# Transformer block: feed-forward, windowed and MoBA attention, second feed-forward

A Trainium2 kernel in raw Bass, and a series of changes to it. Each change is traced through the code, then its result is given.

The kernel runs five instruction streams, one per engine, ordered only by counting semaphores. SP streams 158 weight panels of 128 columns or rows through a ring of four slots; ACT rounds each into `w_hi`, DVE writes the remainder into `w_lo`, and PE multiplies with three passes over the hi and lo parts. PE accumulates in the eight PSUM banks of `ps`, and ACT and DVE evacuate them under counters such as `panel_used`, `y_done` and `xT_in_psum`. Between stages, `norms` interleaves the post-norm, the residual add, the next pre-norm and the evacuation of the transposes for four token tiles, with Pool turning sums of squares into inverse RMS values. Attention walks 16 units per pass, with `turn` lagging `scores` by two units and `values` by three.

## The inputs

The reference program's inputs, by name, type and shape:

~~~text
x: float32 [1, 512, 1024]
ffn1_pre_g: float32 [1, 1024]
ffn1_w_gate: float32 [1, 1024, 2816]
ffn1_w_up: float32 [1, 1024, 2816]
ffn1_w_down: float32 [1, 2816, 1024]
ffn1_post_g: float32 [1, 1024]
mix_pre_g: float32 [1, 1024]
w_in: float32 [1, 1024, 2304]
rel_bias: float32 [32, 16]
moba_out_g: float32 [1, 512]
swa_sinks: float32 [1, 8]
swa_out_g: float32 [1, 512]
w_out: float32 [1, 1024, 1024]
mix_post_g: float32 [1, 1024]
ffn2_pre_g: float32 [1, 1024]
ffn2_w_gate: float32 [1, 1024, 2816]
ffn2_w_up: float32 [1, 1024, 2816]
ffn2_w_down: float32 [1, 2816, 1024]
ffn2_post_g: float32 [1, 1024]
~~~

## The kernel

This version passes the check below. Parts that the changes do not touch are left out, as marked.

~~~python
import math
from contextlib import ExitStack
import numpy as np
import concourse.bass as bass
from concourse import mybir
ALU = mybir.AluOpType
ACT = mybir.ActivationFunctionType
F32 = mybir.dt.float32
F32R = mybir.dt.float32r
BF16 = mybir.dt.bfloat16
P = 128
D = 1024
T = 512
F = 2816
KD = D // P
NT = T // P
NF = F // P
HD = 64
W_MOBA = 512
W_SWA = 512
BUCKETS = 32
MAX_DISTANCE = 128
WINDOW = 128
EPS = 1e-6
NEG = -1e30
BIG = 3.0e38
SCALE = HD ** -0.5
RING = 4
UP1 = 0
DOWN1 = UP1 + 2 * NF
IN = DOWN1 + NF
OUT = IN + 18
UP2 = OUT + D // P
DOWN2 = UP2 + 2 * NF
PANELS = DOWN2 + NF
LEAD = 2
PAIRS = 4
UNITS = 16
DRAIN = 3
AT_SQUARE, AT_NORMALISE, AT_TURN, AT_SPLIT = (11, 12, 13, 14), (12, 14, 15, 16), (14, 16, 17, 18), (14, 17, 18, 19)
SPLIT_AT = (1, 5, 9, 13)
LAST_SPLIT_AT = (1, 3, 5, 8)
TAB = 640
def bucket_ranges():
    exact = BUCKETS // 2
    def bucket(n):
        if n < exact:
            return n
        large = exact + int(np.float32(np.log(np.float32(n) / np.float32(exact)) / np.float32(math.log(MAX_DISTANCE / exact)))
                            * np.float32(BUCKETS - exact))
        return min(large, BUCKETS - 1)
    of = [bucket(n) for n in range(T)]
    return [(of.index(b), T - of[::-1].index(b)) for b in range(BUCKETS)]
def build(nc, x, ffn1_pre_g, ffn1_w_gate, ffn1_w_up, ffn1_w_down, ffn1_post_g, mix_pre_g, w_in, rel_bias,
# ... lines 55 to 57 left out
    with ctx:
        def sb(name, shape, dt=F32, scope=ctx):
            return scope.enter_context(nc.sbuf_tensor(name, shape, dt))
        def sem(name):
            return ctx.enter_context(nc.semaphore(name))
        ps = ctx.enter_context(nc.psum_tensor("ps", [P, 8, 512], F32))
# ... lines 64 to 111 left out
        PITCH = 24 * TAB
        scratch = nc.dram_tensor("bias_rows", (P * PITCH,), F32, kind="Internal").ap()
# ... lines 114 to 120 left out
        hs_hi_ready, hs_lo_ready = sem("hs_hi_ready"), sem("hs_lo_ready")
        y_done, ssy_done, rsy_done = sem("y_done"), sem("ssy_done"), sem("rsy_done")
        branch_done, x_ready = sem("branch_done"), sem("x_ready")
        ssx_done, rsx_done, xn_ready = sem("ssx_done"), sem("rsx_done"), sem("xn_ready")
        xT_in_psum, xT_hi_ready, xT_lo_ready = sem("xT_in_psum"), sem("xT_hi_ready"), sem("xT_lo_ready")
        const_ready, pool_step, ident_ready = sem("const_ready"), sem("pool_step"), sem("ident_ready")
        ms_done = sem("ms_done")
        rows_ready, rows_stored = sem("rows_ready"), sem("rows_stored")
        nsink_ready = sem("nsink_ready")
        ks_ready, vs_ready, vT_ready, turned_values = sem("ks_ready"), sem("vs_ready"), sem("vT_ready"), sem("turned_values")
        qs_ready, qm_ready, km_ready, vm_ready = sem("qs_ready"), sem("qm_ready"), sem("km_ready"), sem("vm_ready")
        bias_s_loaded, bias_m_loaded, sink_ready = sem("bias_s_loaded"), sem("bias_m_loaded"), sem("sink_ready")
        scores_done, logits_done, exp_done = sem("scores_done"), sem("logits_done"), sem("exp_done")
        pT_in_psum, pT_by_act, pT_by_dve = sem("pT_in_psum"), sem("pT_by_act"), sem("pT_by_dve")
        pv_done, rinv_done, att_done = sem("pv_done"), sem("rinv_done"), sem("att_done")
        ssa_done, rsa_done, an_ready = sem("ssa_done"), sem("rsa_done"), sem("an_ready")
        aT_in_psum, aT_hi_ready, aT_lo_ready = sem("aT_in_psum"), sem("aT_hi_ready"), sem("aT_lo_ready")
        out_stored = sem("out_stored")
        dve_held = sem("dve_held")
        def bank2(tok):
            return ps[:, 2 * tok:2 * tok + 2, :].rearrange("p b n -> p (b n)")
        def att_cols(h):
            return slice(W_MOBA, D) if h < NT else slice(0, W_MOBA)
        def att_bank(h):
            return 1 if h < NT else 6 + h % 2
        def unit(k):
            win, e, qt = k < 8, k // 4 % 2, k % 4
            return win, e, qt, list(range(max(qt - 1, 0), qt + 1)) if win else list(range(qt + 1))
        def lagging(i, k, lag):
            return (i, k - lag) if k >= lag else (i - 1, k - lag + UNITS)
        def has_lagging(k, lag, first):
            return k - lag < UNITS and (k >= lag or not first)
        def wait_loaded(eng, c, i=0):
            n = c // RING + i + 1
            if c % RING == 0 and c >= IN:
                n = n + (c // RING + i - IN // RING if c < UP2 else UP2 // RING - 1 - IN // RING)
            eng.wait_ge(raw_loaded[c % RING], 16 * n)
        def wait_split(eng, c, i=0):
            eng.wait_ge(hi_ready, c + 4 * i + 1)
            eng.wait_ge(lo_ready, c + 4 * i + 1)
        def stationary_weights(c):
            return [w[:, c % RING, :].rearrange("p (k f) -> p k f", f=P) for w in (w_hi, w_lo)]
        block = ctx.enter_context(nc.Block())
        def hold_here(eng, counter):
            eng.sem_inc(counter, 1)
        @block.sync
        def _(sp):
            def load_x(t):
                sp.dma_start(xres[:, t, :], x[0, t * P:(t + 1) * P, :]).then_inc(x_loaded[t], 16)
            def wait_free(c, i):
                sp.wait_ge(lo_ready, c + 4 * i - RING + 1)
            def column_panel(c, i, w, col, free=True):
                if free:
                    wait_free(c, i)
                sp.dma_start(raw[:, c % RING, :].rearrange("p (k f) -> p k f", f=P),
                             w[0, :, bass.ds(col, P)].rearrange("(k p) f -> p k f", p=P)) \
                    .then_inc(raw_loaded[c % RING], 16)
            def row_panel(c, i, w, row):
                wait_free(c, i)
                parts = 2 if c % RING == 0 and IN <= c < UP2 else 1
                for n in range(parts):
                    cols = slice(n * (D // parts), (n + 1) * (D // parts))
                    sp.dma_start(raw[:, c % RING, cols], w[0, bass.ds(row, P), cols]).then_inc(raw_loaded[c % RING], 16)
            def up_panels(base, w_gate, w_up):
                if base == 0:
                    for j in range(RING):
                        load_x(j)
                        if j % 2 == 0:
                            continue
                        for p in (j - 1, j):
                            column_panel(p, 0, (w_gate, w_up)[p % 2], p // 2 * P, free=False)
                with sp.Fori(1 if base == 0 else 0, NF // 2) as i:
                    for j in range(RING):
                        column_panel(base + j, i, (w_gate, w_up)[j % 2], (2 * i + j // 2) * P)
            def down_panels(base, w):
                for d in range(2):
                    row_panel(base + d, 0, w, d * P)
                with sp.Fori(0, (NF - 2) // RING) as i:
                    for j in range(RING):
                        row_panel(base + 2 + j, i, w, (2 + 4 * i + j) * P)
# ... lines 201 to 219 left out
            for t in range(NT):
                sp.wait_ge(x_ready, 9 + t)
                sp.dma_start(out[0, t * P:(t + 1) * P, :], xres[:, t, :]).then_inc(out_stored, 16)
            sp.wait_ge(out_stored, 16 * NT)
        @block.gpsimd
        def _(pool):
            def gain(dst, src, done, c0=0, n=D):
                pool.dma_start(dst[:, c0:c0 + n], src.to_broadcast([P, n])).then_inc(done, 16)
# ... lines 228 to 234 left out
            def inverse_rms(ss, ms, rs, done, scale):
                eps = EPS * (4 if scale == 4.0 / D else 1)
                nc.gpsimd.tensor_scalar(ms, ss, scale, eps, ALU.mult, ALU.add).then_inc(ms_done, 1)
                n_ms[0] += 1
                pool.wait_ge(ms_done, n_ms[0])
                nc.gpsimd.tensor_tensor(rs, ms, expo[:, 0:ms.shape[1]], ALU.pow).then_inc(done, 1)
            def pre(n):
                pool.wait_ge(ssx_done, n + 1)
                inverse_rms(ssx[:, n:n + 1], msx[:, n:n + 1], rsx[:, n:n + 1], rsx_done, 1.0 / D)
            def of_att(h):
                pool.wait_ge(ssa_done, h + 1)
                inverse_rms(ssa[:, h:h + 1], msa[:, h:h + 1], rsa[:, h:h + 1], rsa_done, 1.0 / W_MOBA)
            def post(m, scale):
                pool.wait_ge(ssy_done, m + 1)
                inverse_rms(ssy[:, m:m + 1], msy[:, m:m + 1], rsy[:, m:m + 1], rsy_done, scale)
            for t in range(NT):
# ... lines 251 to 259 left out
            pool.wait_ge(small_loaded, 48)
            nc.gpsimd.tensor_scalar(nsink[:, :], sinks[:, :], -1.0, None, ALU.mult).then_inc(nsink_ready, 1)
            for b, (first, end) in enumerate(bucket_ranges()):
                nc.gpsimd.tensor_copy(rows[:, :, T - end:T - first],
# ... lines 264 to 274 left out
            for t in range(NT):
                post(t, 4.0 / D)
                pre(4 + t)
            pool.wait_ge(branch_done, 4)
            gain(g_b, mix_post_g, gain_b)
            pool.wait_ge(xn_ready, 8)
# ... lines 281 to 298 left out
            def two_rows(offset, pitch, n):
                return skewed[:, bass.ds(offset, 2 * pitch)].rearrange("q (e r) -> q e r", e=2)[:, :, 0:n]
# ... lines 301 to 311 left out
        def _(pe):
            def three_passes(dst, a, b, start, stop):
                nc.tensor.matmul(dst, a[0], b[0], start=start, stop=False)
                nc.tensor.matmul(dst, a[0], b[1], start=False, stop=False)
                return nc.tensor.matmul(dst, a[1], b[0], start=False, stop=stop)
            def columns_product(c, bank, ks=range(KD), tokens=slice(0, T)):
                w = stationary_weights(c)
                for k in ks:
                    last = three_passes(ps[:, bank, tokens], [v[:, k, :] for v in w],
                                        [xT_hi[:, k, tokens], xT_lo[:, k, tokens]], k == 0, k == KD - 1)
                return last
            def first_panels(c, banks, n):
                for half in range(2):
                    pe.wait_ge(xT_hi_ready, 2 * (n + 2 * half + 2))
                    pe.wait_ge(xT_lo_ready, 2 * (n + 2 * half + 2))
                    for j in range(RING):
                        if half == 0:
                            wait_split(pe, c + j)
                        last = columns_product(c + j, banks[j], tokens=slice(T // 2 * half, T // 2 * (half + 1)))
                        if half == 1:
                            last.then_inc(panel_used, 1)
                        elif j in (0, 2):
                            transposes(n + 2 + j // 2)
            def up_tile(base, i, t):
                before = 0 if base == UP1 else NF
                pe.wait_ge(h_done, before + 2 * i + t - 1)
                for side in range(2):
                    wait_split(pe, base + 2 * t + side, i)
                    columns_product(base + 2 * t + side, 2 * side + t).then_inc(panel_used, 1)
            def up(base, n):
                first_panels(base, (0, 2, 1, 3), n)
                with pe.Fori(1, NF // 2) as i:
                    for t in range(2):
                        up_tile(base, i, t)
            def row_products(c, act_hi, act_lo, tok, start, stop, halves=(0, 1)):
                lhs = [act_hi[:, tok * P:(tok + 1) * P], act_lo[:, tok * P:(tok + 1) * P]]
                for half in halves:
                    cols = slice(512 * half, 512 * half + 512)
                    last = three_passes(ps[:, 2 * tok + half, :], lhs,
                                        [w_hi[:, c % RING, cols], w_lo[:, c % RING, cols]], start, stop)
                return last
            def down_panel(base, d, i=0, start=False):
                c = base + d
                wait_split(pe, c, i)
                n = (0 if base == DOWN1 else NF) + d + 4 * i + 1
                pe.wait_ge(hs_hi_ready, n)
                pe.wait_ge(hs_lo_ready, n)
                for tok in (2, 3, 0, 1):
                    if start and tok == 0:
                        pe.wait_ge(h_done, NF if base == DOWN1 else 2 * NF)
                    last = row_products(c, hs_hi[:, d % RING, :], hs_lo[:, d % RING, :], tok, start, False)
                last.then_inc(panel_used, 1)
            def transposes(n):
                tok = n % NT
                pe.wait_ge(xn_ready, n + 1)
                for k in range(KD):
                    last = nc.tensor.transpose(ps[:, 2 * tok + k // 4, k % 4 * P:(k % 4 + 1) * P],
                                               xn[:, n % 2, k * P:(k + 1) * P], ident[:, :])
                last.then_inc(xT_in_psum, 1)
            def last_rows(c0, acts, chain, staged=None):
                for tok in range(NT):
                    for j in range(RING):
                        if tok == 0:
                            wait_split(pe, c0 + j)
                            if staged is not None:
                                pe.wait_ge(hs_hi_ready, staged + j + 1)
                                pe.wait_ge(hs_lo_ready, staged + j + 1)
                        a_hi, a_lo = acts(j)
                        last = row_products(c0 + j, a_hi, a_lo, tok, False, j == RING - 1)
                        if tok == NT - 1:
                            last.then_inc(panel_used, 1)
                        elif j == RING - 1:
                            last.then_inc(y_done, 1)
                        if chain is not None and tok >= 2 and j == 1:
                            transposes(chain + tok - 2)
            def down(base, chain):
                for d in range(2):
                    down_panel(base, d, start=d == 0)
                with pe.Fori(0, (NF - 2) // RING - 1) as i:
                    for j in range(RING):
                        down_panel(base, 2 + j, i)
                d0 = NF - RING
                last_rows(base + d0, lambda j: (hs_hi[:, (d0 + j) % RING, :], hs_lo[:, (d0 + j) % RING, :]), chain,
                          (0 if base == DOWN1 else NF) + d0)
            pe.wait_ge(ident_ready, 1)
            for t in range(2):
                transposes(t)
            up(UP1, 0)
            down(DOWN1, 4)
            def values_to_tokens():
                for tok in range(NT):
                    last = nc.tensor.transpose(ps[:, 1, tok * P:(tok + 1) * P], vT[:, tok * P:(tok + 1) * P], ident[:, :])
                last.then_inc(turned_values, 1)
            def project(i, k, following):
# ... lines 406 to 411 left out
                if k == 0:
                    wait_split(pe, IN + 4, i)
                if k == 4:
                    pe.wait_ge(qm_ready, i + 1)
                    wait_split(pe, IN + 5, i)
                if k == 8:
                    pe.wait_ge(km_ready, i + 1)
                    wait_split(pe, IN + 6, i)
                if k == 12:
                    pe.wait_ge(vm_ready, i + 1)
                    wait_split(pe, IN + 7, i)
                last = columns_product(IN + 4 + j, j % 2, [2 * (k % 4), 2 * (k % 4) + 1])
                if k % 4 == 3:
                    last.then_inc(panel_used, 1)
            def scores(i, k):
                win, e, qt, kts = unit(k)
                g = UNITS * i + k
                if k == 0:
                    pe.wait_ge(qs_ready, i + 1)
                if k == 1 and isinstance(i, int) and i == 0:
                    pe.wait_ge(qm_ready, 1)
# ... lines 433 to 438 left out
                elif g >= 2:
                    pe.wait_ge(logits_done, g - 1)
                q, kk = (qs, ksT) if win else (qm, km)
                rows_ = slice(HD * e, HD * e + HD)
                nc.tensor.matmul(ps[:, 2 + k % 2, 0:len(kts) * P], q[rows_, qt * P:(qt + 1) * P],
                                 kk[rows_, kts[0] * P:(kts[-1] + 1) * P], start=True, stop=True).then_inc(scores_done, 1)
            def turn(i, k, first):
                win, e, qt, kts = unit(k)
                g = UNITS * i + k
                pe.wait_ge(exp_done, g + 1)
                if k >= 2 or not first:
                    pe.wait_ge(pT_by_act if k % 2 == 0 else pT_by_dve, 8 * i + k // 2)
                for n in range(len(kts)):
                    last = nc.tensor.transpose(ps[:, 4 + k % 2, n * P:(n + 1) * P], prob[:, k % RING, n * P:(n + 1) * P],
                                               ident[:, :])
                last.then_inc(pT_in_psum, 1)
            def values(i, k, first):
                win, e, qt, kts = unit(k)
                pe.wait_ge(pT_by_act if k % 2 == 0 else pT_by_dve, 8 * i + k // 2 + 1)
                if qt == 0 and (k >= 8 or not first):
                    pe.wait_ge(att_done, 4 * i + k // 4 - 1)
                if k == 8:
                    pe.wait_ge(vm_ready, i + 1)
                v = vs if win else vm
                for n, kt in enumerate(kts):
                    last = nc.tensor.matmul(ps[:, 6 + k // 4 % 2, qt * HD:(qt + 1) * HD], pT[:, k % 2, n * P:(n + 1) * P],
                                            v[:, kt, HD * e:HD * e + HD], start=n == 0, stop=n == len(kts) - 1)
                last.then_inc(pv_done, 1)
            first_panels(IN, (0, 1, 2, 3), 4)
            pe.wait_ge(vT_ready, 1)
            values_to_tokens()
            pe.wait_ge(ks_ready, 1)
            pe.wait_ge(vs_ready, 1)
            def att_transposes(h):
                pe.wait_ge(an_ready, h + 1)
                if h == 0:
                    pe.wait_ge(vm_ready, PAIRS)
                elif h < NT:
                    pe.wait_ge(aT_lo_ready, h)
                elif h < NT + 2:
                    pe.wait_ge(att_done, 4 * PAIRS)
                else:
                    pe.wait_ge(aT_lo_ready, h - 1)
                for n in range(4):
                    last = nc.tensor.transpose(ps[:, att_bank(h), n * P:(n + 1) * P],
                                               xn[:, h % 4 // 2, (h % 2 * 4 + n) * P:(h % 2 * 4 + n + 1) * P], ident[:, :])
                last.then_inc(aT_in_psum, 1)
            def window_rows(d, tok, halves=(0, 1)):
                k = W_MOBA // P + d
                return row_products(OUT + d, xT_hi[:, k, :], xT_lo[:, k, :], tok, d == 0, False, halves)
            def window_output(k):
                if k in AT_TURN:
                    att_transposes(AT_TURN.index(k))
                if 15 <= k < 15 + RING:
                    d = k - 15
                    if k == 15:
                        pe.wait_ge(km_ready, PAIRS)
                        pe.wait_ge(aT_hi_ready, 1)
                        pe.wait_ge(aT_lo_ready, 1)
                    wait_split(pe, OUT + d)
                    window_rows(d, 0, (0,))
            def attention(i, first, following):
                for k in range(UNITS if following else UNITS + DRAIN):
                    if k < UNITS:
                        scores(i, k)
                    if has_lagging(k, 2, first):
                        turn(*lagging(i, k, 2), first)
                    if has_lagging(k, 3, first):
                        values(*lagging(i, k, 3), first)
                    if k < UNITS:
                        project(i, k, following)
                    if not following:
                        window_output(k)
# ... lines 512 to 529 left out
            for d in range(RING):
                if d == 0:
                    pe.wait_ge(aT_lo_ready, 2 * NT)
                window_rows(d, 3).then_inc(panel_used, 1)
            last_rows(OUT + RING, lambda j: (xT_hi[:, j, :], xT_lo[:, j, :]), 8)
            up(UP2, 8)
            down(DOWN2, None)
        @block.scalar
        def _(act):
            def split_hi(c, i=0, first=False):
                wait_loaded(act, c, i)
                if not first:
                    act.wait_ge(panel_used, c + 4 * i - RING + 1)
                nc.scalar.activation(w_hi[:, c % RING, :], raw[:, c % RING, :], ACT.Copy).then_inc(hi_ready, 1)
            squares = []
            def square_sum(src, dst, done, count):
                if len(squares) >= 2:
                    act.wait_ge(*squares[-2])
                nc.scalar.activation(junk[:, len(squares) % 2, 0:src.shape[1]], src, ACT.Square, accum_out=dst) \
                    .then_inc(done, 1)
                squares.append((done, count))
            def sum_y(m):
                if m % NT < NT - 1:
                    act.wait_ge(y_done, (NT - 1) * (m // NT) + m % NT + 1)
                else:
                    act.wait_ge(panel_used, (DOWN1 + NF, OUT + D // P, DOWN2 + NF)[m // NT])
                square_sum(bank2(m % NT), ssy[:, m:m + 1], ssy_done, m + 1)
            def sum_x(n, y=None):
                if y is not None:
                    act.wait_ge(x_ready, y + 1)
                square_sum(xres[:, n % NT, :], ssx[:, n:n + 1], ssx_done, n + 1)
            def turned_hi(n):
                tok = n % NT
                act.wait_ge(xT_in_psum, n + 1)
                for b in range(2):
                    nc.scalar.activation(xT_hi[:, 4 * b:4 * b + 4, tok * P:(tok + 1) * P],
                                         ps[:, 2 * tok + b, :].rearrange("p (k t) -> p k t", t=P), ACT.Copy) \
                        .then_inc(xT_hi_ready, 1)
            def silu(base, i, t):
                n = (0 if base == UP1 else NF) + 2 * i + t
                act.wait_ge(panel_used, base + 4 * i + 2 * t + 1)
                if not isinstance(i, int) or base == UP2:
                    act.wait_ge(h_done, n - 1)
                nc.scalar.activation(tmp[:, 512 * t:512 * t + 512], ps[:, t, :], ACT.Silu).then_inc(silu_done, 1)
            def up(base, down_base):
                for t in range(2):
                    split_hi(base + RING + t)
                    silu(base, 0, t)
                for d in range(2):
                    stage_hidden(down_base, d)
                with act.Fori(1, NF // 2) as i:
                    for t in range(2):
                        for side in range(2):
                            split_hi(base + 2 * t + side + LEAD, i)
                        silu(base, i, t)
            def stage_hidden(base, d, i=0):
                if d >= RING or not isinstance(i, int):
                    act.wait_ge(panel_used, base + d + 4 * i - RING + 1)
                act.wait_ge(h_done, (0 if base == DOWN1 else NF) + d + 4 * i + 1)
                nc.scalar.activation(hs_hi[:, d % RING, :], hT[:, bass.ds(d + 4 * i, 1), :].rearrange("p a t -> p (a t)"),
                                     ACT.Copy).then_inc(hs_hi_ready, 1)
            def down(base, chain):
                for d in range(2):
                    split_hi(base + d + LEAD)
                    stage_hidden(base, d + LEAD)
                with act.Fori(0, (NF - 2) // RING - 1) as i:
                    for j in range(RING):
                        split_hi(base + 2 + j + LEAD, i)
                        stage_hidden(base, 2 + j + LEAD, i)
                for d in range(NF - RING, NF - LEAD):
                    split_hi(base + d + LEAD)
                    stage_hidden(base, d + LEAD)
            def norms(m, n, following):
                for t in range(2):
                    sum_y(m + t)
                    sum_x(n + t, m + t)
                turned_hi(n)
                sum_y(m + 2)
                split_hi(following)
                turned_hi(n + 1)
                split_hi(following + 1)
                sum_x(n + 2, m + 2)
                sum_y(m + 3)
                split_hi(following + 2)
                turned_hi(n + 2)
                sum_x(n + 3, m + 3)
                split_hi(following + 3)
                turned_hi(n + 3)
            for t in range(0, NT, 2):
                for u in (t, t + 1):
                    act.wait_ge(x_loaded[u], 16)
                    sum_x(u)
                if t == 2:
                    split_hi(2, first=True)
# ... lines 624 to 633 left out
            norms(0, 4, IN)
            def evacuate(dst, wait, count, ready, bank, scale=1.0):
                act.wait_ge(wait, count)
                nc.scalar.activation(dst, ps[:, bank, :], ACT.Copy, scale=scale).then_inc(ready, 1)
            def project(i, k, following):
                at = SPLIT_AT if following else LAST_SPLIT_AT
                if k in at:
                    split_hi(IN + 4 + LEAD + at.index(k), i)
                if k == 4:
                    evacuate(km[:, :], panel_used, IN + 4 * i + 5, km_ready, 0)
                if k == 10:
                    evacuate(vm[:, :, :].rearrange("p t c -> p (t c)"), turned_values, i + 2, vm_ready, 1)
                if k == 12 and following:
                    evacuate(qs[:, :], panel_used, IN + 4 * i + 7, qs_ready, 0, SCALE)
            def exponent(i, k, first):
                win, e, qt, kts = unit(k)
                g = UNITS * i + k
                act.wait_ge(logits_done, g + 1)
                if k >= RING or not first:
                    act.wait_ge(pT_in_psum, g - RING + 1)
                if k % 4 == 0 and not first:
                    act.wait_ge(att_done, 4 * i + k // 4 - 3)
                if k == 0:
                    act.wait_ge(sink_ready, 3 * (i + 1))
                n = len(kts) * P
                src = s_win[:, e, k % 2, 2 * P - n:2 * P + 1] if win else s_moba[:, k % 2, 0:n]
                nc.scalar.activation(prob[:, k % RING, 0:n + win], src, ACT.Exp, scale=-1.0, bias=nmax[:, k:k + 1],
                                     accum_out=psumrow[:, k:k + 1]).then_inc(exp_done, 1)
            def evacuate_turned(i, k, first):
                if k % 2:
                    return
                n = len(unit(k)[3]) * P
                act.wait_ge(pT_in_psum, UNITS * i + k + 1)
                if k >= 2 or not first:
                    act.wait_ge(pv_done, UNITS * i + k - 1)
                nc.scalar.activation(pT[:, 0, 0:n], ps[:, 4, 0:n], ACT.Copy).then_inc(pT_by_act, 1)
            evacuate(ksT[:, :], panel_used, IN + 1, ks_ready, 0)
            split_hi(IN + 4)
            split_hi(IN + 5)
            evacuate(vs[:, :, :].rearrange("p t c -> p (t c)"), turned_values, 1, vs_ready, 1)
            evacuate(qs[:, :], panel_used, IN + 3, qs_ready, 2, SCALE)
            def sum_att(h):
                square_sum(att[:, h % NT, att_cols(h)], ssa[:, h:h + 1], ssa_done, h + 1)
            def att_hi(h):
                tok, k0 = h % NT, att_cols(h).start // P
                act.wait_ge(aT_in_psum, h + 1)
                nc.scalar.activation(xT_hi[:, k0:k0 + 4, tok * P:(tok + 1) * P],
                                     ps[:, att_bank(h), :].rearrange("p (k t) -> p k t", t=P), ACT.Copy) \
                    .then_inc(aT_hi_ready, 1)
            def window_output(k):
                if k in AT_SQUARE:
                    if k == AT_SQUARE[0]:
                        act.wait_ge(att_done, 4 * PAIRS - 2)
                    sum_att(AT_SQUARE.index(k))
                if k in AT_SPLIT:
                    att_hi(AT_SPLIT.index(k))
            def attention(i, first, following):
                for k in range(UNITS if following else UNITS + DRAIN):
                    if k < UNITS:
                        exponent(i, k, first)
                    if has_lagging(k, 2, first):
                        evacuate_turned(*lagging(i, k, 2), first)
                    if k < UNITS:
                        project(i, k, following)
                    if not following:
                        window_output(k)
# ... lines 700 to 703 left out
            att_hi(NT - 1)
            act.wait_ge(att_done, 4 * PAIRS)
            for t in range(NT):
                sum_att(NT + t)
            for t in range(NT):
                att_hi(NT + t)
            for d in range(RING):
                split_hi(OUT + RING + d)
            norms(4, 8, UP2)
            up(UP2, DOWN2)
            down(DOWN2, None)
            for t in range(NT):
                sum_y(8 + t)
        @block.vector
        def _(dve):
            def split_lo(c, i=0):
                dve.wait_ge(hi_ready, c + 4 * i + 1)
                nc.vector.tensor_tensor(w_lo[:, c % RING, :], raw[:, c % RING, :], w_hi[:, c % RING, :].bitcast(F32),
                                        ALU.subtract).then_inc(lo_ready, 1)
            def branch(m, g):
                dve.wait_ge(rsy_done, m + 1)
                if m % NT:
                    dve.wait_ge(x_ready, m)
                nc.vector.scalar_tensor_tensor(out=tmp[:, :], in0=bank2(m % NT), scalar=rsy[:, m:m + 1], in1=g[:, :],
                                               op0=ALU.mult, op1=ALU.mult).then_inc(branch_done, 1)
            def residual(m):
                dve.wait_ge(branch_done, m + 1)
                nc.vector.tensor_tensor(xres[:, m % NT, :], xres[:, m % NT, :], tmp[:, :], ALU.add).then_inc(x_ready, 1)
            def normalise(n, g):
                dve.wait_ge(rsx_done, n + 1)
                if n >= 2:
                    dve.wait_ge(xT_in_psum, n - 1)
                nc.vector.scalar_tensor_tensor(out=xn[:, n % 2, :], in0=xres[:, n % NT, :], scalar=rsx[:, n:n + 1],
                                               in1=g[:, :], op0=ALU.mult, op1=ALU.mult).then_inc(xn_ready, 1)
            def turned_lo(n):
                tok = n % NT
                for b in range(2):
                    dve.wait_ge(xT_hi_ready, 2 * n + b + 1)
                    span = (slice(None), slice(4 * b, 4 * b + 4), slice(tok * P, (tok + 1) * P))
                    nc.vector.tensor_tensor(xT_lo[span], ps[:, 2 * tok + b, :].rearrange("p (k t) -> p k t", t=P),
                                            xT_hi[span].bitcast(F32), ALU.subtract).then_inc(xT_lo_ready, 1)
            def hidden(base, i, t):
                n = (0 if base == UP1 else NF) + 2 * i + t
                dve.wait_ge(silu_done, n + 1)
                dve.wait_ge(panel_used, base + 4 * i + 2 * t + 2)
                nc.vector.tensor_tensor(hT[:, bass.ds(2 * i + t, 1), :].rearrange("p a t -> p (a t)"),
                                        ps[:, 2 + t, :], tmp[:, 512 * t:512 * t + 512], ALU.mult).then_inc(h_done, 1)
            def up(base, down_base):
                for t in range(2):
                    split_lo(base + RING + t)
                    hidden(base, 0, t)
                for d in range(2):
                    stage_hidden(down_base, d)
                with dve.Fori(1, NF // 2) as i:
                    for t in range(2):
                        for side in range(2):
                            split_lo(base + 2 * t + side + LEAD, i)
                        hidden(base, i, t)
            def stage_hidden(base, d, i=0):
                dve.wait_ge(hs_hi_ready, (0 if base == DOWN1 else NF) + d + 4 * i + 1)
                nc.vector.tensor_tensor(hs_lo[:, d % RING, :], hT[:, bass.ds(d + 4 * i, 1), :].rearrange("p a t -> p (a t)"),
                                        hs_hi[:, d % RING, :].bitcast(F32), ALU.subtract).then_inc(hs_lo_ready, 1)
            def down(base):
                for d in range(2):
                    split_lo(base + d + LEAD)
                    stage_hidden(base, d + LEAD)
                with dve.Fori(0, (NF - 2) // RING - 1) as i:
                    for j in range(RING):
                        split_lo(base + 2 + j + LEAD, i)
                        stage_hidden(base, 2 + j + LEAD, i)
                for d in range(NF - RING, NF - LEAD):
                    split_lo(base + d + LEAD)
                    stage_hidden(base, d + LEAD)
            def norms(m, n, g_post, g_pre, following):
                for t in range(2):
                    branch(m + t, g_post)
                    residual(m + t)
                    normalise(n + t, g_pre)
                turned_lo(n)
                branch(m + 2, g_post)
                split_lo(following)
                residual(m + 2)
                turned_lo(n + 1)
                split_lo(following + 1)
                normalise(n + 2, g_pre)
                branch(m + 3, g_post)
                residual(m + 3)
                split_lo(following + 2)
                turned_lo(n + 2)
                normalise(n + 3, g_pre)
                split_lo(following + 3)
                turned_lo(n + 3)
            dve.wait_ge(gain_a, 16)
            for t in range(0, NT, 2):
                normalise(t, g_a)
                normalise(t + 1, g_a)
                if t == 2:
                    split_lo(2)
                    split_lo(3)
                    turned_lo(2)
                    turned_lo(3)
# ... lines 805 to 813 left out
            norms(0, 4, g_b, g_c, IN)
            def evacuate(dst, count, ready, bank, scale=1.0):
                dve.wait_ge(panel_used, count)
                nc.vector.tensor_scalar(dst, ps[:, bank, :], scale, None, ALU.mult).then_inc(ready, 1)
            def project(i, k, following):
                at = SPLIT_AT if following else LAST_SPLIT_AT
                if k in at:
                    split_lo(IN + 4 + LEAD + at.index(k), i)
                if k == 8:
                    evacuate(vT[:, :], IN + 4 * i + 6, vT_ready, 1)
            def queries(i):
                evacuate(qm[:, :], IN + 4 * i + 4, qm_ready, 1, SCALE)
# ... lines 826 to 844 left out
            def evacuate_turned(i, k, first):
                if k % 2 == 0:
                    return
                n = len(unit(k)[3]) * P
                dve.wait_ge(pT_in_psum, UNITS * i + k + 1)
                if k >= 2 or not first:
                    dve.wait_ge(pv_done, UNITS * i + k - 1)
                nc.vector.tensor_copy(pT[:, 1, 0:n], ps[:, 5, 0:n]).then_inc(pT_by_dve, 1)
            def head_done(i, h):
                g = 4 * i + h
                win, e = h < 2, h % 2
                dve.wait_ge(pv_done, 4 * (g + 1))
                dve.wait_ge(exp_done, 4 * (g + 1))
                nc.vector.reciprocal(rinv[:, 4 * h:4 * h + 4], psumrow[:, 4 * h:4 * h + 4]).then_inc(rinv_done, 1)
                dve.wait_ge(rinv_done, g + 1)
                col = W_MOBA + (i + 4 * e) * HD if win else (2 * i + e) * HD
                nc.vector.tensor_tensor(att[:, :, bass.ds(col, HD)],
                                        ps[:, 6 + e, 0:4 * HD].rearrange("p (t c) -> p t c", c=HD),
                                        rinv[:, 4 * h:4 * h + 4].rearrange("p (t a) -> p t a", a=1)
                                        .to_broadcast([P, NT, HD]), ALU.mult).then_inc(att_done, 1)
            evacuate(vT[:, :], IN + 2, vT_ready, 1)
            evacuate(qm[:, :], IN + 4, qm_ready, 3, SCALE)
            split_lo(IN + 4)
            split_lo(IN + 5)
            def normalise_att(h):
                dve.wait_ge(rsa_done, h + 1)
                if h >= NT:
                    dve.wait_ge(aT_in_psum, h - NT + 1)
                cols = att_cols(h)
                nc.vector.scalar_tensor_tensor(out=xn[:, h % 4 // 2, h % 2 * 512:(h % 2 + 1) * 512],
                                               in0=att[:, h % NT, cols], scalar=rsa[:, h:h + 1], in1=g_a[:, cols],
                                               op0=ALU.mult, op1=ALU.mult).then_inc(an_ready, 1)
            def att_lo(h):
                tok, k0 = h % NT, att_cols(h).start // P
                dve.wait_ge(aT_hi_ready, h + 1)
                span = (slice(None), slice(k0, k0 + 4), slice(tok * P, (tok + 1) * P))
                nc.vector.tensor_tensor(xT_lo[span], ps[:, att_bank(h), :].rearrange("p (k t) -> p k t", t=P),
                                        xT_hi[span].bitcast(F32), ALU.subtract).then_inc(aT_lo_ready, 1)
            def window_output(k):
                if k in AT_NORMALISE:
                    if k == AT_NORMALISE[0]:
                        dve.wait_ge(gain_a, 48)
                    normalise_att(AT_NORMALISE.index(k))
                if k in AT_SPLIT:
                    att_lo(AT_SPLIT.index(k))
# ... lines 890 to 928 left out
_INS = ['x', 'ffn1_pre_g', 'ffn1_w_gate', 'ffn1_w_up', 'ffn1_w_down', 'ffn1_post_g', 'mix_pre_g', 'w_in', 'rel_bias',
        'moba_out_g', 'swa_sinks', 'swa_out_g', 'w_out', 'mix_post_g', 'ffn2_pre_g', 'ffn2_w_gate', 'ffn2_w_up',
        'ffn2_w_down', 'ffn2_post_g']
_OUTS = [((1, T, D), 'float32')]
def kernel(**inputs):
# ... lines 934 to 939 left out
    for name in _INS:
        a = _np.ascontiguousarray(inputs[name])
        arrays[f"in_{name}_dram"] = a
        args.append(nc.dram_tensor(f"in_{name}_dram", a.shape, _mybir.dt.from_np(a.dtype), kind="ExternalInput").ap())
    for i, (shape, dtype) in enumerate(_OUTS):
        dt = _mybir.dt.from_np(_np.dtype(dtype))
        args.append(nc.dram_tensor(f"out_{i}_dram", shape, dt, kind="ExternalOutput").ap())
# ... lines 947 to 951 left out
~~~

## The check

Each version is built for the chip and then run in the instruction-level simulator with its race detector on. The run must end, and the outputs must be finite and agree with the reference within bounds. A version can fail by a data race (a PSUM bank conflict among them), a semaphore race, a deadlock, NaN or inf, wrong values, a read of memory that it has not written, or a refusal by the build. The simulator fills memory that was never written with NaN and refuses most reads of bytes that still belong to an earlier tile.

## Change 1, to the kernel above

~~~diff
--- before.py
+++ after.py
@@ -468,7 +468,6 @@
             pe.wait_ge(vT_ready, 1)
             values_to_tokens()
             pe.wait_ge(ks_ready, 1)
-            pe.wait_ge(vs_ready, 1)
             def att_transposes(h):
                 pe.wait_ge(an_ready, h + 1)
                 if h == 0:
@@ -607,8 +606,8 @@
                 sum_y(m + 2)
                 split_hi(following)
                 turned_hi(n + 1)
+                sum_x(n + 2, m + 2)
                 split_hi(following + 1)
-                sum_x(n + 2, m + 2)
                 sum_y(m + 3)
                 split_hi(following + 2)
                 turned_hi(n + 2)
@@ -721,14 +720,15 @@
                 nc.vector.tensor_tensor(w_lo[:, c % RING, :], raw[:, c % RING, :], w_hi[:, c % RING, :].bitcast(F32),
                                         ALU.subtract).then_inc(lo_ready, 1)
             def branch(m, g):
-                dve.wait_ge(rsy_done, m + 1)
+                dve.wait_ge(ssy_done, m + 1)
                 if m % NT:
                     dve.wait_ge(x_ready, m)
-                nc.vector.scalar_tensor_tensor(out=tmp[:, :], in0=bank2(m % NT), scalar=rsy[:, m:m + 1], in1=g[:, :],
-                                               op0=ALU.mult, op1=ALU.mult).then_inc(branch_done, 1)
+                nc.vector.tensor_tensor(tmp[:, :], bank2(m % NT), g[:, :], ALU.mult).then_inc(branch_done, 1)
             def residual(m):
                 dve.wait_ge(branch_done, m + 1)
-                nc.vector.tensor_tensor(xres[:, m % NT, :], xres[:, m % NT, :], tmp[:, :], ALU.add).then_inc(x_ready, 1)
+                dve.wait_ge(rsy_done, m + 1)
+                nc.vector.scalar_tensor_tensor(out=xres[:, m % NT, :], in0=tmp[:, :], scalar=rsy[:, m:m + 1],
+                                               in1=xres[:, m % NT, :], op0=ALU.mult, op1=ALU.add).then_inc(x_ready, 1)
             def normalise(n, g):
                 dve.wait_ge(rsx_done, n + 1)
                 if n >= 2:
~~~

The change drops PE's `vs_ready` wait, moves `sum_x(n + 2, m + 2)` before `split_hi(following + 1)`, and moves the `rsy` scaling from `branch`, now waiting on `ssy_done`, into `residual`. Two things are to be checked: whether another wait orders PE's reads of `vs` and rewrites of bank 1 after ACT's evacuation, and whether `residual` reads `tmp` and `rsy` only once both are complete.

On ACT, the copy `evacuate(vs[:, :, :].rearrange("p t c -> p (t c)"), turned_values, 1, vs_ready, 1)` reads bank 1 and precedes `evacuate(qs[:, :], panel_used, IN + 3, qs_ready, 2, SCALE)`. The Trainium skill, "PSUM — Partial Sum Buffer", gives ScalarE a strict FIFO queue, so `qs_ready` at 1 stands behind the `vs` copy. PE's `scores` at `k == 0` waits `qs_ready` at `i + 1`; `project`, which writes bank `j % 2`, follows it in the unit, and `values` lags three units. Both uses are ordered.

`residual` waits `branch_done` at `m + 1`, raised by the instruction that writes `tmp`, and `rsy_done` at `m + 1`, raised by Pool's `post(m)` on writing `rsy[:, m:m + 1]`. Both operands are complete. `branch` waits `ssy_done`, so it reads `bank2(m % NT)` after ACT's square.

The moved `sum_x(n + 2, m + 2)` needs `x_ready` at `m + 3`. On DVE, `split_lo(following)` precedes `residual(m + 2)` and needs only `split_hi(following)`, which ACT issues before the moved step. No circle forms.

Verdict: it passes the check.

Result: the version passed the check.

## Change 2, to the kernel above

~~~diff
--- before.py
+++ after.py
@@ -39,7 +39,7 @@
 DRAIN = 3
 AT_SQUARE, AT_NORMALISE, AT_TURN, AT_SPLIT = (11, 12, 13, 14), (12, 14, 15, 16), (14, 16, 17, 18), (14, 17, 18, 19)
 SPLIT_AT = (1, 5, 9, 13)
-LAST_SPLIT_AT = (1, 3, 5, 8)
+LAST_SPLIT_AT = (1, 3, 5, 15)
 TAB = 640
 def bucket_ranges():
     exact = BUCKETS // 2
~~~

The change moves the fourth panel split of the last attention pass, that of `OUT + 3`, from unit 8 to unit 15 on both ACT and DVE. Two things are to be checked: whether nothing that ACT or DVE needs to reach unit 15 depends on that split, and whether PE's use of `OUT + 3` in `window_output` waits for both `hi_ready` and `lo_ready` of it.

With `i` at 3, index 3 names panel 66 + 4 + 2 + 3 + 12 = 87, which is `OUT + 3`. `split_hi` waits `panel_used` at 84; panel 83 is the one PE awaits at `k == 4`, and its increment comes at `k % 4 == 3`, unit 7. Before unit 15's `scores`, PE's panel waits stop at `IN + 5` + 12 = 83, and `att_transposes(0)` at unit 14 waits `an_ready` and `vm_ready`. ACT and DVE split 84, 85 and 86 at units 1, 3 and 5. On SP, the load of panel 91, into the same slot 3, is the first to wait for panel 87's split, and no step up to unit 15 reads panel 91. Unit 15 is reached without the split.

In `window_output`, `d` is 3 at `k` 18, and `wait_split(pe, OUT + d)` waits `hi_ready` and `lo_ready` at 88. Splits stay in panel order, so only panel 87 raises either count to 88; `split_lo` itself waits `hi_ready` at 88. `window_rows(d, 0, (0,))` therefore reads slot 3 with both halves written, and the wait at unit 18 is met from unit 15.

Verdict: it passes the check.

Result: the version passed the check.

## Change 3, on top of change 2

~~~diff
--- before.py
+++ after.py
@@ -38,7 +38,7 @@
 UNITS = 16
 DRAIN = 3
 AT_SQUARE, AT_NORMALISE, AT_TURN, AT_SPLIT = (11, 12, 13, 14), (12, 14, 15, 16), (14, 16, 17, 18), (14, 17, 18, 19)
-SPLIT_AT = (1, 5, 9, 13)
+SPLIT_AT = (1, 6, 9, 14)
 LAST_SPLIT_AT = (1, 3, 5, 15)
 TAB = 640
 def bucket_ranges():
@@ -457,6 +457,8 @@
                 pe.wait_ge(pT_by_act if k % 2 == 0 else pT_by_dve, 8 * i + k // 2 + 1)
                 if qt == 0 and (k >= 8 or not first):
                     pe.wait_ge(att_done, 4 * i + k // 4 - 1)
+                if k == 0 and first:
+                    pe.wait_ge(vs_ready, 1)
                 if k == 8:
                     pe.wait_ge(vm_ready, i + 1)
                 v = vs if win else vm
@@ -468,7 +470,6 @@
             pe.wait_ge(vT_ready, 1)
             values_to_tokens()
             pe.wait_ge(ks_ready, 1)
-            pe.wait_ge(vs_ready, 1)
             def att_transposes(h):
                 pe.wait_ge(an_ready, h + 1)
                 if h == 0:
@@ -600,15 +601,16 @@
                     split_hi(base + d + LEAD)
                     stage_hidden(base, d + LEAD)
             def norms(m, n, following):
-                for t in range(2):
-                    sum_y(m + t)
-                    sum_x(n + t, m + t)
+                sum_y(m)
+                sum_x(n, m)
+                sum_y(m + 1)
                 turned_hi(n)
+                sum_x(n + 1, m + 1)
                 sum_y(m + 2)
                 split_hi(following)
                 turned_hi(n + 1)
+                sum_x(n + 2, m + 2)
                 split_hi(following + 1)
-                sum_x(n + 2, m + 2)
                 sum_y(m + 3)
                 split_hi(following + 2)
                 turned_hi(n + 2)
@@ -669,9 +671,9 @@
                 nc.scalar.activation(pT[:, 0, 0:n], ps[:, 4, 0:n], ACT.Copy).then_inc(pT_by_act, 1)
             evacuate(ksT[:, :], panel_used, IN + 1, ks_ready, 0)
             split_hi(IN + 4)
+            evacuate(qs[:, :], panel_used, IN + 3, qs_ready, 2, SCALE)
             split_hi(IN + 5)
             evacuate(vs[:, :, :].rearrange("p t c -> p (t c)"), turned_values, 1, vs_ready, 1)
-            evacuate(qs[:, :], panel_used, IN + 3, qs_ready, 2, SCALE)
             def sum_att(h):
                 square_sum(att[:, h % NT, att_cols(h)], ssa[:, h:h + 1], ssa_done, h + 1)
             def att_hi(h):
@@ -775,14 +777,16 @@
                     split_lo(base + d + LEAD)
                     stage_hidden(base, d + LEAD)
             def norms(m, n, g_post, g_pre, following):
-                for t in range(2):
-                    branch(m + t, g_post)
-                    residual(m + t)
-                    normalise(n + t, g_pre)
+                branch(m, g_post)
+                residual(m)
+                normalise(n, g_pre)
+                branch(m + 1, g_post)
+                residual(m + 1)
                 turned_lo(n)
+                normalise(n + 1, g_pre)
                 branch(m + 2, g_post)
+                residual(m + 2)
                 split_lo(following)
-                residual(m + 2)
                 turned_lo(n + 1)
                 split_lo(following + 1)
                 normalise(n + 2, g_pre)
@@ -863,8 +867,8 @@
                                         rinv[:, 4 * h:4 * h + 4].rearrange("p (t a) -> p t a", a=1)
                                         .to_broadcast([P, NT, HD]), ALU.mult).then_inc(att_done, 1)
             evacuate(vT[:, :], IN + 2, vT_ready, 1)
+            split_lo(IN + 4)
             evacuate(qm[:, :], IN + 4, qm_ready, 3, SCALE)
-            split_lo(IN + 4)
             split_lo(IN + 5)
             def normalise_att(h):
                 dve.wait_ge(rsa_done, h + 1)
~~~

The change shifts two `SPLIT_AT` units, moves PE's `vs_ready` wait into `values`, and reorders steps in `norms` and the first evacuations and splits on ACT and DVE. Two things are to be checked: whether PE leaves bank 1 and `vs` alone until ACT has evacuated `vs`, and whether the new `norms` orders on ACT and DVE form no cyclic wait with PE's `transposes`.

ACT now copies `qs` before `vs`, so `qs_ready` says nothing of `vs`. In the first pass `has_lagging(k, 3, first)` admits `values` at `k` 3, for unit 0, and there `pe.wait_ge(vs_ready, 1)` precedes the matmuls reading `v`. Panel `IN + 5`, which goes to bank 1, is awaited only at `if k == 4`. Both uses follow the copy. The copy needs `turned_values` at 1 and panel counts from `first_panels`, all raised before attention.

Take `m` 0, `n` 4. PE's `transposes(4)` needs `normalise(4)`, which DVE issues before `branch(1)`. ACT's `turned_hi(4)` follows `sum_y(1)`, which needs `y_done` at 2, raised at `tok` 1. `sum_x(5, 1)` needs `residual(1)`, issued ahead of `turned_lo(4)`; `turned_lo(4)` needs `turned_hi(4)`, ahead of `sum_x(5, 1)`. `normalise(5)` then releases `transposes(5)`.

`split_hi(66)` wants `panel_used` at 63, raised at `tok` 3, `j` 0, before `transposes(5)`. `sum_x(6, 2)` wants `residual(2)`, now ahead of `split_lo(66)`. Each of these waits names an earlier step, so no circle closes.

Verdict: it passes the check.

Result: the version passed the check.

## Change 4, on top of change 3

~~~diff
--- before.py
+++ after.py
@@ -38,7 +38,7 @@
 UNITS = 16
 DRAIN = 3
 AT_SQUARE, AT_NORMALISE, AT_TURN, AT_SPLIT = (11, 12, 13, 14), (12, 14, 15, 16), (14, 16, 17, 18), (14, 17, 18, 19)
-SPLIT_AT = (1, 6, 9, 14)
+SPLIT_AT = (1, 5, 9, 13)
 LAST_SPLIT_AT = (1, 3, 5, 15)
 TAB = 640
 def bucket_ranges():
@@ -382,7 +382,7 @@
                             last.then_inc(panel_used, 1)
                         elif j == RING - 1:
                             last.then_inc(y_done, 1)
-                        if chain is not None and tok >= 2 and j == 1:
+                        if chain is not None and tok >= 2 and j == 0:
                             transposes(chain + tok - 2)
             def down(base, chain):
                 for d in range(2):
@@ -457,8 +457,6 @@
                 pe.wait_ge(pT_by_act if k % 2 == 0 else pT_by_dve, 8 * i + k // 2 + 1)
                 if qt == 0 and (k >= 8 or not first):
                     pe.wait_ge(att_done, 4 * i + k // 4 - 1)
-                if k == 0 and first:
-                    pe.wait_ge(vs_ready, 1)
                 if k == 8:
                     pe.wait_ge(vm_ready, i + 1)
                 v = vs if win else vm
@@ -470,6 +468,7 @@
             pe.wait_ge(vT_ready, 1)
             values_to_tokens()
             pe.wait_ge(ks_ready, 1)
+            pe.wait_ge(vs_ready, 1)
             def att_transposes(h):
                 pe.wait_ge(an_ready, h + 1)
                 if h == 0:
@@ -609,8 +608,8 @@
                 sum_y(m + 2)
                 split_hi(following)
                 turned_hi(n + 1)
+                split_hi(following + 1)
                 sum_x(n + 2, m + 2)
-                split_hi(following + 1)
                 sum_y(m + 3)
                 split_hi(following + 2)
                 turned_hi(n + 2)
@@ -671,9 +670,9 @@
                 nc.scalar.activation(pT[:, 0, 0:n], ps[:, 4, 0:n], ACT.Copy).then_inc(pT_by_act, 1)
             evacuate(ksT[:, :], panel_used, IN + 1, ks_ready, 0)
             split_hi(IN + 4)
-            evacuate(qs[:, :], panel_used, IN + 3, qs_ready, 2, SCALE)
             split_hi(IN + 5)
             evacuate(vs[:, :, :].rearrange("p t c -> p (t c)"), turned_values, 1, vs_ready, 1)
+            evacuate(qs[:, :], panel_used, IN + 3, qs_ready, 2, SCALE)
             def sum_att(h):
                 square_sum(att[:, h % NT, att_cols(h)], ssa[:, h:h + 1], ssa_done, h + 1)
             def att_hi(h):
@@ -723,14 +722,15 @@
                 nc.vector.tensor_tensor(w_lo[:, c % RING, :], raw[:, c % RING, :], w_hi[:, c % RING, :].bitcast(F32),
                                         ALU.subtract).then_inc(lo_ready, 1)
             def branch(m, g):
-                dve.wait_ge(rsy_done, m + 1)
+                dve.wait_ge(ssy_done, m + 1)
                 if m % NT:
                     dve.wait_ge(x_ready, m)
-                nc.vector.scalar_tensor_tensor(out=tmp[:, :], in0=bank2(m % NT), scalar=rsy[:, m:m + 1], in1=g[:, :],
-                                               op0=ALU.mult, op1=ALU.mult).then_inc(branch_done, 1)
+                nc.vector.tensor_tensor(tmp[:, :], bank2(m % NT), g[:, :], ALU.mult).then_inc(branch_done, 1)
             def residual(m):
                 dve.wait_ge(branch_done, m + 1)
-                nc.vector.tensor_tensor(xres[:, m % NT, :], xres[:, m % NT, :], tmp[:, :], ALU.add).then_inc(x_ready, 1)
+                dve.wait_ge(rsy_done, m + 1)
+                nc.vector.scalar_tensor_tensor(out=xres[:, m % NT, :], in0=tmp[:, :], scalar=rsy[:, m:m + 1],
+                                               in1=xres[:, m % NT, :], op0=ALU.mult, op1=ALU.add).then_inc(x_ready, 1)
             def normalise(n, g):
                 dve.wait_ge(rsx_done, n + 1)
                 if n >= 2:
@@ -867,8 +867,8 @@
                                         rinv[:, 4 * h:4 * h + 4].rearrange("p (t a) -> p t a", a=1)
                                         .to_broadcast([P, NT, HD]), ALU.mult).then_inc(att_done, 1)
             evacuate(vT[:, :], IN + 2, vT_ready, 1)
+            evacuate(qm[:, :], IN + 4, qm_ready, 3, SCALE)
             split_lo(IN + 4)
-            evacuate(qm[:, :], IN + 4, qm_ready, 3, SCALE)
             split_lo(IN + 5)
             def normalise_att(h):
                 dve.wait_ge(rsa_done, h + 1)
~~~

The change restores several earlier orders, issues the `last_rows` transposes at `j == 0`, and moves the `rsy` scaling from `branch`, now waiting on `ssy_done`, into `residual`. Two things are to be checked: whether the `xn_ready` counts those transposes await can be reached without later PE work, and whether `branch` reads `bank2(m % NT)` after ACT's square and before PE overwrites it.

PE's `transposes(4)` now follows the `j` 0 product of `tok` 2 and waits `xn_ready` at 5. That count runs from `y_done` 1, raised at the end of `tok` 0, through `sum_y(0)`, `branch(0)`, `residual(0)`, `sum_x(4, 0)` and Pool's `pre(4)` to `normalise(4)`. `transposes(5)` at `tok` 3 waits 6: `normalise(5)` needs `y_done` 2 from `tok` 1, and `turned_hi(4)` needs the transposes of `tok` 2. Both counts rest on earlier PE work. `split_hi(66)` wants `panel_used` at 63, raised just before `transposes(5)`; `split_hi(67)`, now ahead of `sum_x(6, 2)`, wants 64 from `j` 1, which PE reaches once `transposes(5)` is released.

`square_sum(bank2(m % NT), ssy[:, m:m + 1], ssy_done, m + 1)` raises `ssy_done` once per `m`, and `branch` waits it at `m + 1`, so DVE reads after ACT. `residual` waits `branch_done` and `rsy_done`; `sum_x` waits its `x_ready`; Pool's `rsx_done` then admits `normalise`, whose `xn_ready` releases the transposes into the same banks. Those writes follow both reads.

Verdict: it passes the check.

Result: the version passed the check.

## Change 5, on top of change 3

~~~diff
--- before.py
+++ after.py
@@ -38,7 +38,7 @@
 UNITS = 16
 DRAIN = 3
 AT_SQUARE, AT_NORMALISE, AT_TURN, AT_SPLIT = (11, 12, 13, 14), (12, 14, 15, 16), (14, 16, 17, 18), (14, 17, 18, 19)
-SPLIT_AT = (1, 6, 9, 14)
+SPLIT_AT = (1, 5, 9, 13)
 LAST_SPLIT_AT = (1, 3, 5, 15)
 TAB = 640
 def bucket_ranges():
@@ -137,6 +137,11 @@
         aT_in_psum, aT_hi_ready, aT_lo_ready = sem("aT_in_psum"), sem("aT_hi_ready"), sem("aT_lo_ready")
         out_stored = sem("out_stored")
         dve_held = sem("dve_held")
+        def wait_y(eng, m):
+            if m % NT < NT - 1:
+                eng.wait_ge(y_done, (NT - 1) * (m // NT) + m % NT + 1)
+            else:
+                eng.wait_ge(panel_used, (DOWN1 + NF, OUT + D // P, DOWN2 + NF)[m // NT])
         def bank2(tok):
             return ps[:, 2 * tok:2 * tok + 2, :].rearrange("p b n -> p (b n)")
         def att_cols(h):
@@ -382,7 +387,7 @@
                             last.then_inc(panel_used, 1)
                         elif j == RING - 1:
                             last.then_inc(y_done, 1)
-                        if chain is not None and tok >= 2 and j == 1:
+                        if chain is not None and tok >= 2 and j == 0:
                             transposes(chain + tok - 2)
             def down(base, chain):
                 for d in range(2):
@@ -457,8 +462,6 @@
                 pe.wait_ge(pT_by_act if k % 2 == 0 else pT_by_dve, 8 * i + k // 2 + 1)
                 if qt == 0 and (k >= 8 or not first):
                     pe.wait_ge(att_done, 4 * i + k // 4 - 1)
-                if k == 0 and first:
-                    pe.wait_ge(vs_ready, 1)
                 if k == 8:
                     pe.wait_ge(vm_ready, i + 1)
                 v = vs if win else vm
@@ -470,6 +473,7 @@
             pe.wait_ge(vT_ready, 1)
             values_to_tokens()
             pe.wait_ge(ks_ready, 1)
+            pe.wait_ge(vs_ready, 1)
             def att_transposes(h):
                 pe.wait_ge(an_ready, h + 1)
                 if h == 0:
@@ -550,10 +554,7 @@
                     .then_inc(done, 1)
                 squares.append((done, count))
             def sum_y(m):
-                if m % NT < NT - 1:
-                    act.wait_ge(y_done, (NT - 1) * (m // NT) + m % NT + 1)
-                else:
-                    act.wait_ge(panel_used, (DOWN1 + NF, OUT + D // P, DOWN2 + NF)[m // NT])
+                wait_y(act, m)
                 square_sum(bank2(m % NT), ssy[:, m:m + 1], ssy_done, m + 1)
             def sum_x(n, y=None):
                 if y is not None:
@@ -671,9 +672,9 @@
                 nc.scalar.activation(pT[:, 0, 0:n], ps[:, 4, 0:n], ACT.Copy).then_inc(pT_by_act, 1)
             evacuate(ksT[:, :], panel_used, IN + 1, ks_ready, 0)
             split_hi(IN + 4)
-            evacuate(qs[:, :], panel_used, IN + 3, qs_ready, 2, SCALE)
             split_hi(IN + 5)
             evacuate(vs[:, :, :].rearrange("p t c -> p (t c)"), turned_values, 1, vs_ready, 1)
+            evacuate(qs[:, :], panel_used, IN + 3, qs_ready, 2, SCALE)
             def sum_att(h):
                 square_sum(att[:, h % NT, att_cols(h)], ssa[:, h:h + 1], ssa_done, h + 1)
             def att_hi(h):
@@ -723,14 +724,15 @@
                 nc.vector.tensor_tensor(w_lo[:, c % RING, :], raw[:, c % RING, :], w_hi[:, c % RING, :].bitcast(F32),
                                         ALU.subtract).then_inc(lo_ready, 1)
             def branch(m, g):
-                dve.wait_ge(rsy_done, m + 1)
+                wait_y(dve, m)
                 if m % NT:
                     dve.wait_ge(x_ready, m)
-                nc.vector.scalar_tensor_tensor(out=tmp[:, :], in0=bank2(m % NT), scalar=rsy[:, m:m + 1], in1=g[:, :],
-                                               op0=ALU.mult, op1=ALU.mult).then_inc(branch_done, 1)
+                nc.vector.tensor_tensor(tmp[:, :], bank2(m % NT), g[:, :], ALU.mult).then_inc(branch_done, 1)
             def residual(m):
                 dve.wait_ge(branch_done, m + 1)
-                nc.vector.tensor_tensor(xres[:, m % NT, :], xres[:, m % NT, :], tmp[:, :], ALU.add).then_inc(x_ready, 1)
+                dve.wait_ge(rsy_done, m + 1)
+                nc.vector.scalar_tensor_tensor(out=xres[:, m % NT, :], in0=tmp[:, :], scalar=rsy[:, m:m + 1],
+                                               in1=xres[:, m % NT, :], op0=ALU.mult, op1=ALU.add).then_inc(x_ready, 1)
             def normalise(n, g):
                 dve.wait_ge(rsx_done, n + 1)
                 if n >= 2:
@@ -867,8 +869,8 @@
                                         rinv[:, 4 * h:4 * h + 4].rearrange("p (t a) -> p t a", a=1)
                                         .to_broadcast([P, NT, HD]), ALU.mult).then_inc(att_done, 1)
             evacuate(vT[:, :], IN + 2, vT_ready, 1)
+            evacuate(qm[:, :], IN + 4, qm_ready, 3, SCALE)
             split_lo(IN + 4)
-            evacuate(qm[:, :], IN + 4, qm_ready, 3, SCALE)
             split_lo(IN + 5)
             def normalise_att(h):
                 dve.wait_ge(rsa_done, h + 1)
~~~

The change restores several earlier orders, issues `last_rows` transposes at `j == 0`, starts `branch` on the shared `wait_y`, and applies `rsy` in `residual`. Two things are to be checked: whether ACT's `square_sum` and DVE's `branch` are kept from accessing the banks of `bank2(m % NT)` at once, and whether the earlier transposes overwrite those banks only after both reads, with their `xn_ready` waits reachable.

PE raises `y_done` to 1 at `tok` 0, `j` 3. ACT's `sum_y(0)` calls `wait_y(act, m)` and DVE's `branch(0, g_b)` calls `wait_y(dve, m)`; for `m` 0 both wait `y_done` at 1 and then read `bank2(0)`, banks 0 and 1 on all 128 partitions. ACT's further wait, `squares[-2]`, names its own `sum_x(2)`. DVE's `x_ready` wait is skipped because `m % NT` is 0. The version it starts from waited `rsy_done`, which Pool raises only after `ssy_done`; that wait now stands in `residual`, after the bank read. Nothing orders the two readers in either direction.

The overwrite is guarded: `transposes(4)` waits `xn_ready` at 5, behind `normalise(4)`, `sum_x(4, 0)` and `residual(0)`, which waits `branch_done` and `rsy_done`, so both reads are finished. The count needs nothing that PE issues after `tok` 0, so issuing at `j == 0` is reachable.

The concurrent reads decide. The Trainium skill, "PSUM — Partial Sum Buffer", counts a ScalarE read against a VectorE read on one bank and quadrant as a collision that mostly returns wrong data, so a chip is harmed too: a data race on bank 0.

Verdict: it fails with a data race.

Result: the version failed with a data race.

~~~text
PsumBankConflict: PSUM bank conflict (core 0): Activation READ(ps) and the earlier DVE READ(ps) both use PSUM bank 0, partitions 0-31, and nothing orders them: the earlier instruction is DVE instruction #123 and engine Activation is only synchronized with DVE instructions through #122. Two engines may not access one 2048-byte PSUM bank within the same 32-partition quadrant at the same time, reads included and whether or not their bytes overlap (here partitions 0-127 on DVE and 0-127 on Activation): the bank is one single-ported RAM per partition and the hardware does not arbitrate. On trn2 the NEFF runs to completion and NRT reports TRAINIUM_NC_ERROR_TYPE_PSUM_COLLISION (NRT_EXEC_COMPLETED_WITH_ERR, code 1004), a colliding read can return corrupted data and a colliding Activation or DVE write is mostly dropped; measured for every pairing of a PE write, an Activation read or write and a DVE read or write in one block, clean across quadrants and across banks. Order the two with a semaphore wait, or put them on different banks. (neuron-cc's scheduler fences such pairs, in a pass concourse does not run; Tile serializes the accesses to each PSUM bank.)
[cut]
~~~
